# Transformer trunk with S5 layer, latent attention and modulated feed-forward blocks

A Trainium2 kernel in Tile, and a series of changes to it. Each change is traced through the code, then its result is given.

The kernel runs an S5 state-space layer with a gated output, a feed-forward block, latent attention and a second feed-forward block on a residual held transposed in `self.xT`. Each large product splits its float32 operands into high and low parts and accumulates three TensorE matmuls in a PSUM bank through `mm3`. A build-time clock, advanced by `tick`, decides where queued side work is traced: norm chains, modulation products and output stores are pushed by `later` and popped as matmuls advance the clock. `ada_jobs` forms the modulation columns in `self.mod` from streamed weight rows, using VectorE sums in a rotating `acc` buffer. Tile orders reads and writes of the same bytes, and PSUM tiles rotate through the slots that `banks` gives each tag.

## The inputs

The reference program's inputs, by name, type and shape:

~~~text
x: float32 [1, 512, 1024]
c: float32 [1, 1024]
positions: int32 [1, 512]
ada_w: float32 [2, 1024, 6144]
ada_b: float32 [2, 6144]
norm1_g: float32 [2, 1024]
norm2_g: float32 [2, 1024]
ffn_w_gate: float32 [2, 1024, 2816]
ffn_w_up: float32 [2, 1024, 2816]
ffn_w_down: float32 [2, 2816, 1024]
s5_lam_re: float32 [1, 64, 64]
s5_lam_im: float32 [1, 64, 64]
s5_log_dt: float32 [1, 64]
s5_b_re: float32 [1, 64, 64, 16]
s5_b_im: float32 [1, 64, 64, 16]
s5_c_re: float32 [1, 64, 16, 64]
s5_c_im: float32 [1, 64, 16, 64]
s5_d: float32 [1, 1024]
s5_w_glu: float32 [1, 1024, 1024]
s5_b_glu: float32 [1, 1024]
kv_ada_w: float32 [1024, 2048]
kv_ada_b: float32 [2048]
kv_norm_g: float32 [1024]
w_kv_a: float32 [1024, 288]
kv_a_norm_g: float32 [256]
w_kv_b: float32 [256, 2048]
k_nope_norm_g: float32 [64]
k_rope_norm_g: float32 [32]
mla_w_dq: float32 [1, 1024, 256]
mla_q_norm_g: float32 [1, 256]
mla_w_uq: float32 [1, 256, 1536]
mla_q_nope_norm_g: float32 [1, 64]
mla_q_rope_norm_g: float32 [1, 32]
mla_w_o: float32 [1, 1024, 1024]
~~~

## The kernel

This version passes the check below. Parts that the changes do not touch are left out, as marked.

~~~python
import heapq
import itertools
from contextlib import ExitStack
import numpy as np
import concourse.bass as bass
import concourse.tile as tile
from concourse import mybir
from concourse.masks import make_identity
F32 = mybir.dt.float32
F32R = mybir.dt.float32r
BF16 = mybir.dt.bfloat16
I32 = mybir.dt.int32
AF = mybir.ActivationFunctionType
ALU = mybir.AluOpType
AX = mybir.AxisListType
P = 128
D = 1024
S = 512
F = 2816
KT = D // P
FT = F // P
H = 16
NOPE = 64
ROPE = 32
VD = 64
QK = NOPE + ROPE
EPS = 1e-6
SCALE = float(np.float32(1.0 / np.sqrt(QK)))
MAGIC = 12582912.0
NEG = -1e30
SIN_C = [1.0, -1.66666666e-01, 8.33333188e-03, -1.98409588e-04, 2.75255616e-06, -2.38893151e-08]
COS_C = [1.0, -0.5, 4.16666651e-02, -1.38888676e-03, 2.47998825e-05, -2.71811842e-07]
EXP_C = [1.0, 0.5, 1.66666667e-01, 4.16666667e-02, 8.33333333e-03, 1.38888889e-03, 1.98412698e-04]
ARENA = 128
class Scratch:
    def __init__(self, trunk, kb):
        self.trunk, self.kb, self.tiles = trunk, kb, {}
    def tile(self, shape, dt, tag, name=None):
        if tag not in self.tiles:
            self.tiles[tag] = self.trunk.at(self.kb, shape, dt)
            self.kb += 4 * int(np.prod(shape[1:])) / 1024
        return self.tiles[tag]
class Trunk:
    def __init__(self, ctx, tc, io, out, dbg=None):
# ... lines 45 to 51 left out
        self.const = ctx.enter_context(tc.tile_pool(name="const", bufs=1))
        self.ring = ctx.enter_context(tc.tile_pool(name="ring", bufs=3))
        self.tmp = ctx.enter_context(tc.tile_pool(name="tmp", bufs=2))
        self.psum = None
        self.banks(ps=2, pb=2, ad=4)
        self.xT = self.const.tile([P, KT, S], F32, tag="xT", name="xT")
        self.ctx = ctx
    def name(self, s):
        self.n += 1
        return f"{s}_{self.n}"
    def banks(self, **split):
        if self.psum:
            self.psum.__exit__(None, None, None)
        self.split_ = split
        self.psum = self.tc.tile_pool(name=self.name("psum"), bufs=1, space=bass.MemoryType.PSUM, reuse_waits="tile")
        self.psum_ = self.psum.__enter__()
    def ps(self, tag="ps"):
        return self.psum_.tile([P, 512], F32, tag=tag, name=self.name(tag), bufs=self.split_[tag])
    def at(self, kb, shape, dt=F32):
        key = (kb, tuple(shape), str(dt))
        if key not in self.placed:
            nm = f"a{int(kb)}"
            self.placed[key] = self.nc.alloc_sbuf_tensor_at(self.name(nm), list(shape), dt,
                                                            offset=self.base + int(kb * 1024)).ap()
        return self.placed[key]
    def tiles(self, kb, n, dt=F32R):
        return [self.at(kb + 2 * k, [P, S], dt) for k in range(n)]
    def tick(self, us):
        self.clock += us
        while self.due and self.due[0][0] <= self.clock:
            heapq.heappop(self.due)[2]()
    def later(self, us, fn):
        heapq.heappush(self.due, (self.clock + us, next(self.order), fn))
    def chain(self, steps):
        left = list(steps)
        def go():
            left.pop(0)[1]()
            if left:
                self.later(left[0][0], go)
        self.later(left[0][0], go)
        return left
    def settle(self, left, n=0):
        while len(left) > n:
            self.clock = max(self.clock, self.due[0][0])
            heapq.heappop(self.due)[2]()
    def transpose(self, out, in_, ident):
        self.nc.tensor.transpose(out=out, in_=in_, identity=ident)
        self.tick(0.107)
    def cst(self, shape, dt=F32, name="c"):
        nm = self.name(name)
        return self.const.tile(shape, dt, tag=nm, name=nm)
    def dump(self, key, ap):
        if key in self.dbg:
            self.nc.sync.dma_start(out=self.dbg[key], in_=ap)
    def mul(self, eng, out, a, b):
        return eng.tensor_tensor(out=out, in0=a, in1=b, op=ALU.mult)
    def add(self, eng, out, a, b):
        eng.tensor_tensor(out=out, in0=a, in1=b, op=ALU.add)
    def sub(self, eng, out, a, b):
        eng.tensor_tensor(out=out, in0=a, in1=b, op=ALU.subtract)
    def poly(self, eng, out, x, coefs):
        eng.tensor_scalar(out=out, in0=x, scalar1=coefs[-1], scalar2=None, op0=ALU.mult)
        for c in reversed(coefs[1:-1]):
            eng.scalar_tensor_tensor(out=out, in0=out, scalar=c, in1=x, op0=ALU.add, op1=ALU.mult)
        eng.tensor_scalar(out=out, in0=out, scalar1=coefs[0], scalar2=None, op0=ALU.add)
    def expm1(self, pool, x, n, want_exp=True):
        v = self.nc.vector
        it = iter(range(9))
        t = lambda dt=F32: pool.tile([P, n], dt, tag=f"e{next(it)}", name=self.name("e"))
# ... lines 121 to 134 left out
    def sincos(self, pool, ang, n):
        v = self.nc.vector
        it = iter(range(9))
        t = lambda: pool.tile([P, n], F32, tag=f"sc{next(it)}", name=self.name("t"))
# ... lines 139 to 154 left out
    def rsqrt(self, pool, ss, n, inv_d, tag):
        v = self.nc.vector
        var = pool.tile([P, n], F32, tag=tag + "v", name=self.name("var"))
        sh = pool.tile([P, n], I32, tag=tag + "s", name=self.name("sh"))
        y = pool.tile([P, n], I32, tag=tag + "y", name=self.name("y"))
        t = pool.tile([P, n], F32, tag=tag + "t", name=self.name("t"))
# ... lines 161 to 169 left out
    def setup(self):
        nc, io = self.nc, self.io
        self.ident = self.cst([P, P], name="ident")
        make_identity(nc, self.ident)
        self.ones = self.cst([P, P], name="ones")
        nc.vector.memset(self.ones, 1.0)
        crow = self.at(124, [8, P])
        nc.scalar.dma_start(out=crow, in_=io["c"].rearrange("o (r p) -> (o r) p", p=P))
        self.csil = self.cst([P, 8], name="csil")
        pt = self.ps()
        nc.tensor.transpose(out=pt[:, 0:8], in_=crow, identity=self.ident[0:8, 0:8])
        nc.scalar.activation(out=self.csil, in_=pt[:, 0:8], func=AF.Silu)
        self.mod = self.cst([P, 112], name="mod")
        self.fold = self.cst([P, 32], name="fold")
        nc.vector.tensor_reduce(out=self.fold, in_=self.ident.rearrange("a (b i) -> a i b", i=32), axis=AX.X, op=ALU.add)
    def vectors(self, pool):
        nc, io = self.nc, self.io
        rows = pool.tile([P, P], F32, tag="rows_a", name="rows_a")
        at = 0
        for key, n in (("norm1_g", 16), ("norm2_g", 16), ("kv_norm_g", 8), ("s5_b_glu", 8), ("kv_a_norm_g", 2), ("mla_q_norm_g", 2)):
            ap = io[key]
            src = ap.rearrange("(r p) -> r p", p=P) if len(ap.shape) == 1 else ap.rearrange("l (r p) -> (l r) p", p=P)
            nc.sync.dma_start(out=rows[at:at + n], in_=src)
            at += n
        rows_b = pool.tile([P, P], F32, tag="rows_b", name="rows_b")
        nc.sync.dma_start(out=rows_b[0:96], in_=io["ada_b"].rearrange("l (r p) -> (l r) p", p=P))
        nc.sync.dma_start(out=rows_b[96:112], in_=io["kv_ada_b"].rearrange("(r p) -> r p", p=P))
        cols = self.cst([P, 52], name="cols_a")
        self.adab = self.cst([P, 112], name="cols_b")
        pt = self.ps()
        nc.tensor.transpose(out=pt[:, 0:52], in_=rows[0:52], identity=self.ident[0:52, 0:52])
        nc.tensor.transpose(out=pt[:, 128:240], in_=rows_b[0:112], identity=self.ident[0:112, 0:112])
        nc.vector.tensor_copy(out=cols, in_=pt[:, 0:52])
        nc.vector.tensor_copy(out=self.adab, in_=pt[:, 128:240])
        self.n1g, self.n2g = cols[:, 0:16], cols[:, 16:32]
        self.kvg, self.bglu = cols[:, 32:40], cols[:, 40:48]
        self.kvag, self.qg = cols[:, 48:50], cols[:, 50:52]
    def ada_jobs(self, jobs, w, new, ahead=3):
        nc, v = self.nc, self.nc.vector
        loads = [(src[k * P:(k + 1) * P, col0:col0 + n * P], n) for src, col0, at, n in jobs for k in range(KT)]
        tiles, ends = [], []
        def load():
            if loads:
                src, n = loads.pop(0)
                tiles.append(w(n))
                nc.sync.dma_start(out=tiles[-1], in_=src)
        def product(at, n, k):
            x = tiles.pop(0)
            if k == 0:
                self.acc_ = new(n)
            acc = self.acc_
            if k == 0:
                v.tensor_scalar(out=acc, in0=x, scalar1=self.csil[:, 0:1], scalar2=None, op0=ALU.mult)
            else:
                v.scalar_tensor_tensor(out=acc, in0=x, scalar=self.csil[:, k:k + 1], in1=acc, op0=ALU.mult, op1=ALU.add)
            load()
            if k == KT - 1:
                for a in range(0, n, 4):
                    t = self.tmp.tile([P, 16, 32], F32, tag="t1", name=self.name("at"))
                    v.transpose(out=t.rearrange("a b c -> a (b c)"), in_=acc[:, a * P:(a + 4) * P])
                    if not ends:
                        self.part_ = self.const.tile([P, 8, 4], F32, tag="part", name=self.name("part"), bufs=2)
                    o = at + a - (ends[0] if ends else at)
                    v.tensor_reduce(out=self.part_[:, o:o + 4].rearrange("a m b -> a (m b)"), in_=t, axis=AX.X, op=ALU.add)
                    ends.append(at + a)
                if len(ends) == 2:
                    self.later(3.0, flush)
        def flush():
            if not ends:
                return
            lo, n = ends[0], 4 * len(ends)
            ends.clear()
            pt = self.ps("st")[:, 0:n]
            with self.tc.issue_after(self.last_mm):
                for b in range(4):
                    nc.tensor.matmul(pt[32 * b:32 * b + 32], lhsT=self.fold, rhs=self.part_[:, 0:n, b], start=True, stop=True)
            self.add(v, self.mod[:, lo:lo + n], pt, self.adab[:, lo:lo + n])
        for _ in range(ahead):
            yield load
        for _, _, at, n in jobs:
            for k in range(KT):
                yield lambda at=at, n=n, k=k: product(at, n, k)
        yield flush
    def turned(self, x, half, t, u):
        g = self.nc.gpsimd
        both = lambda a: a.unsqueeze(1).to_broadcast([P, 2, 32])
        self.mul(g, t, x, x)
        self.add(g, u, t[:, 0], t[:, 1])
        self.mul(g, u, u, half)
        self.sub(g, u, half, u)
        self.mul(g, t, x, both(u))
        self.add(g, x, x, t)
    def powers(self, eng, x, t):
        eng.memset(x[:, 0, 0], 1.0)
        eng.memset(x[:, 0, 1], 0.0)
        for lo in (1, 2, 4):
            n = [P, lo, 2, 32]
            a = lambda i: x[:, lo:lo + 1, i:i + 1].to_broadcast(n)
            b, y = x[:, 1:1 + lo], x[:, 1 + lo:1 + 2 * lo]
            t1, t2 = (i[:, 0:lo] for i in t)
            self.mul(eng, t1, a(0), b)
            self.mul(eng, t2, a(1), b)
            self.sub(eng, y[:, :, 0], t1[:, :, 0], t2[:, :, 1])
            self.add(eng, y[:, :, 1], t1[:, :, 1], t2[:, :, 0])
    def s5(self, ada):
        nc, io, tc = self.nc, self.io, self.tc
        v, g = nc.vector, nc.gpsimd
        U0, W0, V0, S0, X0, M0 = 0, 16, 48, 80, 96, 112
        with ExitStack() as es:
            sp = es.enter_context(tc.tile_pool(name="s5c", bufs=1))
            early = Scratch(self, W0 + 24)
            t32 = lambda nm: early.tile([P, 32], F32, tag=nm)
            lam = early.tile([96, P], F32, tag="lam", name="lam")
            nc.sync.dma_start(out=lam[0:32].rearrange("a (b n) -> a b n", b=2),
                              in_=io["s5_lam_re"].rearrange("o (b a) n -> a (o b) n", b=2))
            nc.sync.dma_start(out=lam[32:64].rearrange("a (b n) -> a b n", b=2),
                              in_=io["s5_lam_im"].rearrange("o (b a) n -> a (o b) n", b=2))
            ldt = sp.tile([96, 2], F32, tag="ldt", name="ldt")
            nc.sync.dma_start(out=ldt[64:96], in_=io["s5_log_dt"].rearrange("o (b a) -> a (o b)", b=2))
            braw = self.at(U0, [32, 2, 2, 1024])
            nc.scalar.dma_start(out=braw[:, 0], in_=io["s5_b_re"].rearrange("o (b a) n p -> a (o b) (n p)", b=2))
            nc.scalar.dma_start(out=braw[:, 1], in_=io["s5_b_im"].rearrange("o (b a) n p -> a (o b) (n p)", b=2))
            pr = [self.ps("ad") for _ in range(4)]
            def ada_row(k, i):
                w = self.ring.tile([P, 1024], F32, tag="raw", name=self.name("adaw"), bufs=3)
# ... lines 295 to 313 left out
            lt = early.tile([P, 96], F32, tag="lt", name="lt")
# ... lines 315 to 321 left out
            ss = early.tile([P, 8], F32, tag="ss", name="ss")
            for r in range(8):
                junk = self.tmp.tile([P, 512], F32, tag="t1", name=self.name("junk"))
                nc.scalar.activation(out=junk, in_=xj[:, r], func=AF.Square, accum_out=ss[:, r:r + 1])
            pair = early.tile([P, P], F32, tag="pair", name="pair")
# ... lines 327 to 345 left out
            pw = sp.tile([P, 9, 2, 32], F32, tag="pw", name="pw")
            pw_r, pw_i = pw[:, :, 0], pw[:, :, 1]
            pw_s, pw_d = (sp.tile([P, 9, 32], F32, tag=n, name=n) for n in ("pw_s", "pw_d"))
# ... lines 349 to 366 left out
            pt = lambda n: [early.tile([P, 4, 2, 32], F32, tag=n + i) for i in "12"]
# ... lines 368 to 370 left out
            r8 = sp.tile([P, 32], F32, tag="r8", name="r8")
# ... lines 372 to 374 left out
            rr = [sp.tile([P, 8, 64], F32, tag=f"rr{i}", name=f"rr{i}") for i in range(2)]
# ... lines 376 to 379 left out
            one, far = (sp.tile([P, 9, 2, 32], F32, tag=n, name=n) for n in ("one", "far"))
            early.kb = V0 + 24
            tmp2, gt = [early.tile([P, 2, 32], F32, tag=n) for n in ("g1", "g2")], pt("gt")
            x = one[:, 1]
            a = early.tile([P, 2, 32], F32, tag="cs")
# ... lines 385 to 398 left out
            tn = lambda n: sp.tile([P, 9, 32], F32, tag=n, name=n)
# ... lines 400 to 418 left out
            self.acc = sp.tile([P, 1024], F32, tag="acc", name="acc")
            vrow = sp.tile([64, 3, 16], F32, tag="vrow", name="vrow")
            nc.scalar.dma_start(out=vrow[:, 0:2], in_=io["ada_b"][0, 0:2048].rearrange("(s a p) -> a s p", s=2, p=16))
            nc.scalar.dma_start(out=vrow[:, 2], in_=io["norm1_g"][0].rearrange("(a p) -> a p", p=16))
            vrep = early.tile([64, 3, 8, 16], F32, tag="vrep", name="vrep")
# ... lines 424 to 426 left out
            for i in range(3):
                nc.tensor.transpose(out=pm[:, i * 64:(i + 1) * 64], in_=vrep[:, i].rearrange("a r p -> a (r p)"),
                                    identity=self.ident[0:64, 0:64])
            vec = sp.tile([P, 3, 32, 2], F32, tag="vec", name="vec")
            nc.scalar.copy(out=vec.rearrange("a s g b -> a s b g"), in_=pm[:, 0:192].rearrange("a (s b g) -> a s b g", s=3, b=2))
            sel = sp.tile([P, 16], F32, tag="sel", name="sel")
            nc.vector.tensor_reduce(out=sel, in_=self.ident.rearrange("a (r p) -> a p r", p=16), axis=AX.X, op=ALU.add)
            bd = [self.at(M0 + 4 * i, [P, 32, 32]) for i in range(2)]
            for b, t in zip((b_r, b_i), bd):
# ... lines 436 to 438 left out
            drow = early.tile([32, 2, 16], F32, tag="drow", name="drow")
            nc.scalar.dma_start(out=drow, in_=io["s5_d"].rearrange("o (b a p) -> a (o b) p", b=2, p=16))
            pd = self.ps()
            nc.tensor.transpose(out=pd[0:32, 0:32], in_=drow.rearrange("a b p -> a (b p)"), identity=self.ident[0:32, 0:32])
            eye = early.tile([32, 16], F32, tag="eye", name="eye")
            self.add(v, eye, self.ident[0:32, 0:16], self.ident[0:32, 16:32])
            dcol = early.tile([32, 32], F32, tag="dcol", name="dcol")
            nc.scalar.copy(out=dcol, in_=pd[0:32, 0:32])
            dsk = self.tmp.tile([32, 32, 16], F32, tag="sums", name="dsk", bufs=1)
            self.mul(g, dsk, dcol.unsqueeze(2).to_broadcast([32, 32, 16]), eye.unsqueeze(1).to_broadcast([32, 32, 16]))
            def residual(ft, q):
                px = self.ps("pb")
                for j in range(4):
                    nc.tensor.transpose(out=px[:, j * P:(j + 1) * P], in_=xj[:, q * 4 + j, ft * P:(ft + 1) * P], identity=self.ident)
                dst = self.xT.rearrange("a (b f) (c q j) -> a f q b c j", b=2, q=2, j=4)[:, ft, q]
                for b in range(2):
                    nc.scalar.copy(out=dst[:, b], in_=px.rearrange("a (j b c) -> a b c j", j=4, b=2)[:, b])
# ... lines 456 to 459 left out
            for q in range(8):
                gs = slice(q * 4, q * 4 + 4)
                here = slice(q % 2 * 4, q % 2 * 4 + 4)
                n = [P, 4, 8, 16]
                tab = lambda t, lo: t[:, lo:lo + 8, gs].rearrange("a r g -> a g r").unsqueeze(3).to_broadcast(n)
                rev = lambda t: t[:, 8:0:-1, gs].rearrange("a r g -> a g r").unsqueeze(3).to_broadcast(n)
                mat = lambda t: t[:, gs].unsqueeze(2).to_broadcast(n)
# ... lines 467 to 473 left out
                for i, src in enumerate((k3, k12[:, 1])):
                    pq = self.ps()
                    for j in range(4):
                        done = nc.tensor.transpose(out=pq[:, j * P:(j + 1) * P], in_=src[:, j].rearrange("a r p -> a (r p)"),
                                                   identity=self.ident)
                    copied = nc.scalar.copy(out=ww[q // 2][:, i, here].rearrange("a g n -> a (g n)"), in_=pq)
                with tc.issue_after(done.ins):
                    if q % 2 == 0:
                        row = ada_row(6 + q // 4, q // 2 % 2)
                    residual(q // 2, q % 2)
                with tc.issue_after(copied.ins):
                    nc.scalar.activation(out=xn[:, :, q], in_=xj[:, q].rearrange("a (g p) -> a g p", p=16), func=AF.Copy,
                                         scale=rs[:, q:q + 1])
                kt = self.tmp.tile([P, 4, 8, 16], F32, tag="t0", name=self.name("kt"))
                v_r, v_i = vv[q // 2][:, 0, here], vv[q // 2][:, 1, here]
                with tc.issue_after(turn.ins):
                    self.mul(g, v_r, mat(c_s), tab(pw_r, 0))
                    self.mul(g, v_i, mat(c_r), tab(pw_d, 0))
                    self.mul(g, kt, mat(c_i), tab(pw_s, 0))
                self.sub(g, v_i, v_i, v_r)
                self.sub(g, v_r, v_r, kt)
            dp = es.enter_context(tc.tile_pool(name="s5d", bufs=1, space=bass.MemoryType.DRAM))
            kk = [self.at(X0 + 8 * i, [32, 8, 15, 16]) for i in range(2)]
            tt = [sp.tile([P, 8, 2, 8, 16], F32, tag="tt", name="tt")] + [self.at(W0 + 8 * q, [P, 8, 2, 8, 16]) for q in range(1, 4)]
            def kernels(q):
                k = kk[q % 2]
                if q < 2:
                    v.memset(k[:, :, 0:7], 0.0)
                for h in range(2):
                    pk = self.ps("pb")
                    for j in range(4):
                        o = pk[0:32, j * P:(j + 1) * P]
                        for i in range(2):
                            nc.tensor.matmul(o, lhsT=bd[i][:, q * 8 + h * 4 + j], rhs=vv[q][:, i, h * 4 + j].rearrange("a r p -> a (r p)"),
                                             start=(i == 0), stop=(i == 1))
                    nc.scalar.copy(out=k[:, h * 4:h * 4 + 4, 7:15].rearrange("a g r p -> a g (r p)"),
                                   in_=pk[0:32].rearrange("a (g x) -> a g x", g=4))
                self.add(v, k[:, :, 7], k[:, :, 7], dsk[:, q * 8:q * 8 + 8])
                kd = dp.tile([8, 2, 16, 15, 16], F32, tag=f"kd{q}", name=f"kd{q}")
                nc.sync.dma_start(out=kd.rearrange("g b p w c -> (b p) g (w c)"), in_=k.rearrange("a g w c -> a g (w c)"))
                for r in range(8):
                    nc.sync.dma_start(out=tt[q][r * 16:(r + 1) * 16].rearrange("p g b i c -> p (g b) (i c)"),
                                      in_=kd[:, :, :, 7 - r:15 - r].rearrange("g b p w c -> p (g b) (w c)"))
            sgu = sp.tile([P, 2, 32, 2], F32, tag="sgu", name="sgu")
            for i in range(2):
                for h in range(2):
                    big = self.at(U0 + 8 + h * 2, [P, 32, 16])
                    self.mul(v, big, pr[2 * i + h].rearrange("a (g p) -> a g p", p=16), sel.unsqueeze(1).to_broadcast([P, 32, 16]))
                    v.tensor_reduce(out=sgu[:, i, :, h], in_=big, axis=AX.X, op=ALU.add)
            f3 = lambda t: t.rearrange("a g b -> a (g b)")
            self.add(v, f3(sgu[:, 0]), f3(sgu[:, 0]), f3(vec[:, 0]))
            self.add(v, f3(sgu[:, 1]), f3(sgu[:, 1]), f3(vec[:, 1]))
            v.scalar_tensor_tensor(out=f3(sgu[:, 1]), in0=f3(sgu[:, 1]), scalar=1.0, in1=f3(vec[:, 2]), op0=ALU.add, op1=ALU.mult)
            for _ in range(3):
                next(ada)()
            kernels(0)
            u = self.at(U0, [P, 32, 2, 64])
            for q in range(8):
                pu = self.ps("ad")
                for j in range(4):
                    nc.tensor.transpose(out=pu[:, j * P:(j + 1) * P], in_=xn[:, q * 4 + j].rearrange("a r p -> a (r p)"),
                                        identity=self.ident)
                us = u[:, q * 4:(q + 1) * 4].rearrange("a g b c -> a (g b) c")
                mv = [sgu[:, i, q * 4:(q + 1) * 4].rearrange("a g b -> a (g b)").unsqueeze(2).to_broadcast([P, 8, 64])
                      for i in range(2)]
                if q % 2:
                    for j in range(8):
                        gb = [sgu[:, i, q * 4 + j // 2, j % 2:j % 2 + 1] for i in range(2)]
                        nc.scalar.activation(out=us[:, j], in_=pu[:, j * 64:(j + 1) * 64], func=AF.Identity, scale=gb[1], bias=gb[0])
                else:
                    self.mul(v, us, pu.rearrange("a (g c) -> a g c", c=64), mv[1])
                    self.add(v, us, us, mv[0])
            sb = [self.at(W0, [P, 2, 8, P]), sp.tile([P, 2, 8, P], F32, tag="tt", name="sb")]
            turns = [[sp.tile([P, 8, 64], F32, tag=t, name=t) for t in ("tc", "ts")],
                     [self.at(S0 + 12 + 2 * i, [P, 8, 64]) for i in range(2)]]
            def sums(q):
# ... lines 550 to 555 left out
                k1, k2 = (self.tmp.tile([P, 8, 64], F32, tag="t1", name=self.name("k")) for _ in range(2))
# ... lines 557 to 570 left out
                m1, m2 = (self.tmp.tile([P, 8, 64], F32, tag="t1", name=self.name("m")) for _ in range(2))
# ... lines 572 to 659 left out
    def wsplit(self, shape, src, dst=None):
        nc = self.nc
        raw = self.ring.tile(shape, F32, tag="raw", name=self.name("raw"), bufs=3)
        wh, wl = dst or [self.wring.tile(shape, F32R, tag=t, name=self.name(t)) for t in ("wh", "wl")]
# ... lines 664 to 668 left out
    def wblock(self, w, k0, nk, m0, mw=P, dst=None):
        return self.wsplit([P, nk, mw], w[k0 * P:(k0 + nk) * P, m0:m0 + mw].rearrange("(k p) m -> p k m", p=P), dst)
    def mm3(self, out, lhs, rhs, start, stop):
        mm = self.nc.tensor.matmul
        mm(out, lhsT=lhs[0], rhs=rhs[0], start=start, stop=False)
        mm(out, lhsT=lhs[0], rhs=rhs[1], start=False, stop=False)
        self.last_mm = mm(out, lhsT=lhs[1], rhs=rhs[0], start=False, stop=stop).ins
        self.tick(3 * max(0.107, rhs[0].shape[-1] * 0.000422))
    def split(self, hi, lo, src):
        self.nc.scalar.copy(out=hi, in_=src)
        self.nc.vector.tensor_tensor(out=lo, in0=src, in1=hi.bitcast(F32), op=ALU.subtract)
    def product(self, out, blocks, act, sl):
        at, n = 0, sum(b[0].shape[1] for b in blocks)
        for wh, wl in blocks:
            for k in range(wh.shape[1]):
                hi, lo = act(at)
                self.mm3(out, (wh[:, k], wl[:, k]), (hi[:, sl], lo[:, sl]), at == 0, at == n - 1)
                at += 1
    HALVES = (slice(0, 256), slice(256, 512))
    ALL = slice(0, 512)
    def square(self, m, sl):
        nc = self.nc
        n = sl.stop - sl.start
        if m == 0:
            if sl.start == 0:
                self.sums = self.tmp.tile([P, S], F32, tag="sums", name=self.name("sums"), bufs=1)
            nc.scalar.activation(out=self.sums[:, sl], in_=self.xT[:, m, sl], func=AF.Square)
            return
        sq = self.tmp.tile([P, n], F32, tag="t1", name=self.name("sq"))
        nc.scalar.activation(out=sq, in_=self.xT[:, m, sl], func=AF.Square)
        self.add(nc.vector, self.sums[:, sl], self.sums[:, sl], sq)
    def norm(self, sl, parts):
# ... lines 701 to 704 left out
        def rms():
# ... lines 706 to 711 left out
            st["diag"] = self.tmp.tile([P, n, P], F32, tag="diag", name=self.name("diag"), bufs=1)
            for t in range(n):
                nc.vector.tensor_scalar(out=st["diag"][:, t], in0=self.ident, scalar1=r[:, t:t + 1], scalar2=None, op0=ALU.mult)
        def spread():
            st["rb"] = st["ps"][:, 0:w]
            nc.tensor.matmul(st["rb"], lhsT=self.ones, rhs=st["diag"].rearrange("a t p -> a (t p)"), start=True, stop=True)
        return self.chain([(1.7, rms), (3.1, spread)] + [(0.3 if i == 0 else 0.68, lambda f=f: f(st["rb"])) for i, f in enumerate(parts)])
    def gain(self, g, scale):
        t = self.cst([P, 8], name="sg")
        self.nc.vector.scalar_tensor_tensor(out=t, in0=scale, scalar=1.0, in1=g, op0=ALU.add, op1=ALU.mult)
        return t
    def modulate(self, sg, shift, hi, lo, sl):
        nc, v = self.nc, self.nc.vector
        def part(k, rb):
            t = self.tmp.tile([P, sl.stop - sl.start], F32, tag="t0", name=self.name("xs"))
# ... lines 727 to 731 left out
    def residual(self, m, src, gate, sl):
        self.nc.vector.scalar_tensor_tensor(out=self.xT[:, m, sl], in0=src, scalar=gate[:, m:m + 1], in1=self.xT[:, m, sl],
                                            op0=ALU.mult, op1=ALU.add)
    def outputs(self, blocks, act, done, tail, between):
        for m in range(KT - tail):
            pt = self.ps()
            self.product(pt, blocks(m), act, self.ALL)
            done(m, pt, self.ALL)
        last = [(m, self.ps()) for m in range(KT - tail, KT)]
        for h, sl in enumerate(self.HALVES):
            for m, pt in last:
                self.product(pt[:, sl], blocks(m), act, sl)
                done(m, pt[:, sl], sl)
            between(h)
# ... lines 746 to 755 left out
        def more():
            if one():
                self.later(every, more)
        def rest():
            while one():
                pass
        self.later(start, more)
        return rest
    def glu(self, between, extra):
# ... lines 765 to 770 left out
        def done(m, pt, sl):
            t = self.tmp.tile([P, sl.stop - sl.start], F32, tag="t0", name=self.name("sg"))
            nc.scalar.activation(out=t, in_=pt, func=AF.Sigmoid, bias=self.bglu[:, m:m + 1])
            nc.vector.tensor_tensor(out=t, in0=t, in1=self.gel[:, m, sl], op=ALU.mult)
            self.residual(m, t, gate, sl)
            self.square(m, sl)
        rest = self.spread_out(extra, 0.5, 1.5, lambda: (self.last_raw,))
        def after(h):
            if h == 0:
                rest()
            between(h)
        def blocks(m):
            dst = [self.at(32 + 8 * m + 4 * i, [P, KT, P], F32R) for i in range(2)] if m < 2 else None
            return [self.wblock(self.io["s5_w_glu"][0], 0, KT, m * P, P, dst)]
        self.outputs(blocks, lambda k: (hi[k], lo[k]), done, 6, after)
    PLACES = ((48, 64, 0, 80), (0, 16, 32, 76))
    def ffn_in(self, l):
        o = l * 48
        hi, lo = (self.tiles(kb, KT) for kb in self.PLACES[l][0:2])
        sg = []
        def part(h):
            if not sg:
                sg.append(self.gain(self.n2g[:, l * 8:(l + 1) * 8], self.mod[:, o + 32:o + 40]))
            sl = self.HALVES[h]
            self.norms[h] = self.norm(sl, self.modulate(sg[0], self.mod[:, o + 24:o + 32], hi, lo, sl))
        return part
    def ffn(self, l, done, between, extra=()):
        nc, io = self.nc, self.io
        hi, lo, ah, al = (self.tiles(kb, n) for kb, n in zip(self.PLACES[l], (KT, KT, FT, FT)))
        act = lambda k: (hi[k], lo[k])
        rest = self.spread_out(extra, 24.0, 1.8, lambda: (self.last_raw, self.last_mod))
        def after(h):
            if h == 0:
                rest()
            between(h)
        for m0 in [0] + list(range(2, FT)):
            ms = (0, 1) if m0 == 0 else (m0,)
            bl = [[self.wblock(io[w][l], 0, KT, m * P) for w in ("ffn_w_gate", "ffn_w_up")] for m in ms]
            pp = [[self.ps(), self.ps()] for m in ms]
            for h, sl in enumerate(self.HALVES if m0 == 0 else (self.ALL,)):
                if m0 == 0:
                    self.settle(self.norms[h])
                for i in range(len(ms)):
                    for b, pt in zip(bl[i], pp[i]):
                        self.product(pt[:, sl], [b], act, sl)
            for i, m in enumerate(ms):
                t = self.tmp.tile([P, S], F32, tag="t0", name=self.name("si"))
                nc.scalar.activation(out=t, in_=pp[i][0], func=AF.Silu)
                nc.vector.tensor_tensor(out=t, in0=t, in1=pp[i][1], op=ALU.mult)
                self.split(ah[m], al[m], t)
        blocks = lambda m: [self.wblock(io["ffn_w_down"][l], k0, nk, m * P) for k0, nk in ((0, 8), (8, 8), (16, 6))]
        gate = self.mod[:, l * 48 + 40:l * 48 + 48]
        def fin(m, pt, sl):
            self.residual(m, pt, gate, sl)
            done(m, sl)
        self.outputs(blocks, lambda k: (ah[k], al[k]), fin, 2 if l else 3, after)
    def emit_out(self, m, sl):
        self.later(1.5, lambda: self.emit(m, sl))
    def emit(self, m, sl):
        nc = self.nc
        pt = self.ps("st")
        w = sl.stop - sl.start
        with self.tc.issue_after(self.last_mm):
            for t in range(w // P):
                nc.tensor.transpose(out=pt[:, t * P:(t + 1) * P], in_=self.xT[:, m, sl.start + t * P:sl.start + (t + 1) * P],
                                    identity=self.ident)
        o = self.tmp.tile([P, w // P, P], F32, tag="t1", name=self.name("o"))
        nc.scalar.copy(out=o.rearrange("a t p -> a (t p)"), in_=pt[:, 0:w])
        nc.sync.dma_start(out=self.out[0, sl, m * P:(m + 1) * P].rearrange("(t p) f -> p t f", p=P), in_=o)
    def rope_tables(self, pool):
        nc, io, v = self.nc, self.io, self.nc.vector
        pi = pool.tile([P, 4], I32, tag="pi", name="pi")
        nc.sync.dma_start(out=pi, in_=io["positions"].rearrange("o (t p) -> p (o t)", p=P))
        pf = pool.tile([P, 4], F32, tag="pf", name="pf")
        v.tensor_copy(out=pf, in_=pi)
        inv = (np.float32(1.0) / (np.float32(10000.0) ** (np.arange(0, ROPE, 2, dtype=np.float32) / np.float32(ROPE)))).astype(np.float32)
        it = pool.tile([P, 16], F32, tag="inv", name="inv")
        for j in range(16):
            v.memset(it[:, j:j + 1], float(inv[j]))
        ang = pool.tile([P, 4, 16], F32, tag="rang", name="rang")
# ... lines 851 to 853 left out
    def rope_gains(self, pool, g, cs):
        gb = pool.tile([P, ROPE], F32, tag=self.name("rg"), name=self.name("rg"))
        self.nc.sync.dma_start(out=gb, in_=g.partition_broadcast(P))
        out = []
        for i, j in ((0, 0), (1, 1), (1, 0), (0, 1)):
            t = self.cst([P, 4, 16], name="rt")
            self.mul(self.nc.vector, t, cs[i], gb[:, j * 16:(j + 1) * 16].unsqueeze(1).to_broadcast([P, 4, 16]))
            out.append(t)
        return out
    def rotate(self, eng, tabs, x, y, nh, ts=slice(0, 4)):
# ... lines 864 to 867 left out
        for y_, p, q, op in ((y1, a, b, self.sub), (y2, c, e, self.add)):
            t1 = self.tmp.tile(n, F32, tag="t1", name=self.name("ro"))
            t2 = self.tmp.tile(n, F32, tag="t1", name=self.name("ro"))
            self.mul(eng, t1, x1, p)
            self.mul(eng, t2, x2, q)
            op(eng, y_, t1, t2)
    def mla_setup(self):
        nc, io, v = self.nc, self.io, self.nc.vector
        with self.tc.tile_pool(name="mla_t", bufs=1) as pool:
# ... lines 877 to 889 left out
    OT = [(64 + 4 * i, 66 + 4 * i) for i in range(4)] + [(120, 122), (124, 126), (80, 82), (84, 86)]
    def mla_in(self):
        nc, io, v = self.nc, self.io, self.nc.vector
        sm = self.sm = self.ctx.enter_context(self.tc.tile_pool(name="mla_s", bufs=1))
# ... lines 894 to 898 left out
        self.krope = sm.tile([P, 4, 1, ROPE], F32, tag="krope", name="krope")
        ws = []
        def weights():
            dst = [self.at(kb, [P, 3, 288], F32R) for kb in (44, 124)]
            ws.append([self.wblock(io["w_kv_a"], k0, n, 0, 288, d) for k0, n, d in ((0, 3, dst), (3, 3, None), (6, 2, None))])
            ws.append([self.wblock(io["mla_w_dq"][0], k0, 4, 0, 256) for k0 in (0, 4)])
        def latent(h, i, ss):
            hi, lo, width = ((kh, kl, 288), (qh, ql, 256))[i]
            for t in range(2):
# ... lines 908 to 914 left out
                junk = self.tmp.tile([P, 256], F32, tag="t1", name=self.name("junk"))
                nc.scalar.activation(out=junk, in_=pt[:, 0:256], func=AF.Square, accum_out=ss[:, i, t:t + 1])
                if i == 0:
                    junk = self.tmp.tile([P, ROPE], F32, tag="t1", name=self.name("junk"))
                    nc.scalar.activation(out=junk, in_=pt[:, 256:288], func=AF.Square, accum_out=ss[:, 2, t:t + 1])
                nc.scalar.copy(out=raws[i][:, 2 * h + t], in_=pt[:, 0:width])
        def finish(h, ss):
# ... lines 922 to 942 left out
            def rope():
                kr = self.krope[:, ts]
                self.rotate(nc.gpsimd, self.k_tabs, raws[0][:, ts, 256:288].unsqueeze(2), kr, 1, ts)
                self.mul(nc.gpsimd, kr, kr, st["r"][:, 4:6].unsqueeze(2).unsqueeze(3).to_broadcast([P, 2, 1, ROPE]))
            return self.chain([(1.0, scale), (3.5, lambda: turn(0)), (0.5, lambda: turn(1)), (0.1, rope)])
        def part(h):
            sl = self.HALVES[h]
            if h:
# ... lines 951 to 953 left out
        def latents():
            done = []
            for h in range(2):
                ss = sm.tile([P, 3, 2], F32, tag="ss_l", name=self.name("ss_l"), bufs=2)
# ... lines 958 to 965 left out
    def mla(self, done, between):
        nc, io = self.nc, self.io
        self.vals = [[self.at(96 + 12 * i + 6 * j, [P, 4, 2, 192], F32R) for j in range(2)] for i in range(2)]
        for x in self.vals[0] + self.vals[1]:
            nc.scalar.activation(out=x[:, :, :, 64:128].rearrange("a t r c -> a (t r) c"),
                                 in_=self.ident[:, 0:64].unsqueeze(1).to_broadcast([P, 8, 64]), func=AF.Copy, scale=0.0)
        self.ktm, self.qtm = self.at(52, [P, 4, 4, QK]), self.at(58, [P, 4, 4, QK])
        self.heads = [[[self.at(8 * h + 4 * i + 2 * j, [QK, S], F32R) for j in range(2)] for i in range(2)] for h in range(4)]
        self.probs = [self.at(32 + 5 * i, [P, 1280]) for i in range(2)]
        self.pts = [[self.at(kb + j * w / 256, [P, w], F32R) for j in range(2)] for kb, w in ((42, 512), (46, 384), (49, 384))]
        oT = [[self.at(kb[j], [P, S], F32R) for kb in self.OT] for j in range(2)]
        lat = self.latents()
        self.settle(lat[1])
        self.banks(ps=6, po=2)
        self.project(0)
        for h in range(2):
            self.settle(lat[h])
            if h:
                self.rope_k()
            for t in (2 * h, 2 * h + 1):
                self.project_k(0, t)
        self.norm_k(self.nc.vector)
        for t in range(4):
            self.project_q(0, t)
        self.last = self.norm_q(nc.vector)
        warm = self.sm.tile([P, 4], F32, tag="warm", name="warm")
        with self.tc.issue_after(self.last_act.ins):
            nc.scalar.activation(out=warm, in_=self.ones[:, 0:4], func=AF.Exp)
        for i in range(2):
            for h in range(4):
                self.turn(h, i)
        p = None
        for n in range(17):
            q, h = divmod(n, 4)
            before = p
            if n < 16:
                p, sums = self.scores(h, n)
                self.scale(p, sums)
            if n:
                pieces = self.spread(before)
            if n and h:
                self.fill(q + 1, h)
            if n:
                if n % 2:
                    po = self.ps("po")
                self.weigh(n - 1, po, pieces, oT)
            if not h:
                self.fill(q + 1, h)
        gate = self.mod[:, 64:72]
        def fin(m, pt, sl):
            self.residual(m, pt, gate, sl)
            done(m, sl)
        self.banks(ps=6, st=2)
        self.outputs(lambda m: [self.wblock(io["mla_w_o"][0], 0, KT, m * P)], lambda k: (oT[0][k], oT[1][k]), fin, 6, between)
# ... lines 1020 to 1036 left out
    def project(self, q):
        io = self.io
        self.wkv = self.wblock(io["w_kv_b"], 0, 2, q * 512, 512)
        self.wq = self.wblock(io["mla_w_uq"][0], 0, 2, q * 384, 384)
        self.hss = self.sm.tile([P, 3, 4, 4], F32, tag="hss", name=self.name("hss"), bufs=2)
    def project_k(self, q, t):
# ... lines 1043 to 1048 left out
        sk = self.tmp.tile([P, 4, NOPE], F32, tag="t1", name=self.name("sk"))
# ... lines 1050 to 1054 left out
    def project_q(self, q, t):
# ... lines 1056 to 1060 left out
        sq = self.tmp.tile([P, 4, QK], F32, tag="t1", name=self.name("sq"))
# ... lines 1062 to 1065 left out
    def rope_k(self):
        self.nc.gpsimd.tensor_copy(out=self.ktm[:, :, :, NOPE:QK], in_=self.krope.to_broadcast([P, 4, 4, ROPE]))
    def norm_k(self, eng):
        r = self.rsqrt(self.sm, self.hss[:, 0].rearrange("a t h -> a (t h)"), 16, 1.0 / NOPE, "hk")
        kn = self.ktm.rearrange("a t h c -> a (t h) c")[:, :, 0:NOPE]
        self.mul(eng, kn, kn, r.unsqueeze(2).to_broadcast([P, 16, NOPE]))
    def norm_q(self, eng):
# ... lines 1073 to 1079 left out
        rot = self.tmp.tile([P, 4, 4, ROPE], F32, tag="t0", name=self.name("rot"))
# ... lines 1081 to 1091 left out
    OFF = (0, 128, 384, 768)
    def scores(self, h, n):
# ... lines 1094 to 1096 left out
        mn, su = (self.sm.tile([P, 4], F32, tag=t, name=self.name(t), bufs=3) for t in ("mn", "su"))
# ... lines 1098 to 1109 left out
    def scale(self, p, su):
        rc = self.sm.tile([P, 4], F32, tag="rc", name=self.name("rc"), bufs=3)
# ... lines 1112 to 1116 left out
    PIECES = ((0,), (1,), (2, 3))
# ... lines 1118 to 1130 left out
    def weigh(self, n, po, pieces, oT):
        (vh, vl), hh = self.vals[n // 4 % 2], n % 2
        cols = slice(hh * 64, hh * 64 + P)
        for kts, (hi, lo) in zip(self.PIECES, pieces):
            a = 0
            for k in kts:
                w = (4 - k) * P
                self.mm3(po[:, k * P:S], (vh[:, k, n % 4 // 2, cols], vl[:, k, n % 4 // 2, cols]), (hi[:, a:a + w], lo[:, a:a + w]),
                         hh == 0 and k == 0, hh == 1 and k == 3)
                a += w
        if hh:
            self.split(oT[0][n // 2], oT[1][n // 2], po)
    def run(self):
# ... lines 1144 to 1146 left out
        first, then = [(a0, 16 * P, 16, 8)], [(a0, at * P, at, 8) for at in (24, 32)]
        later = [(a0, at * P, at, 4) for at in (40, 44)] + [(kv, 4 * i * P, 96 + 4 * i, 4) for i in range(4)]
        later += [(a1, 4 * i * P, 48 + 4 * i, 4) for i in range(12)]
        end = self.s5(self.ada_jobs(first, lambda n: self.ring.tile([P, n * P], F32, tag="raw", name=self.name("adaw"), bufs=3),
                              lambda n: self.acc))
        self.banks(ps=6, st=2)
        self.wring = self.ctx.enter_context(self.tc.tile_pool(name="wring", bufs=4, reuse_waits="tile"))
        buf, acc = itertools.cycle((80, 84, 88)), itertools.cycle((92, 76))
        end()
        with self.tc.issue_after(self.s5_last.ins):
            self.mla_setup()
        self.glu(self.ffn_in(0), self.ada_jobs(then, lambda n: self.at(next(buf), [P, n * P]), lambda n: self.at(next(acc), [P, n * P])))
        self.dump("x1", self.xT)
        mla_part = []
        def to_mla(h):
            if not mla_part:
                mla_part.append(self.mla_in())
            mla_part[0](h)
        buf, acc = itertools.cycle((124, 126)), itertools.cycle((44, 46))
        self.ffn(0, self.square, to_mla, self.ada_jobs(later, lambda n: self.at(next(buf), [P, n * P]), lambda n: self.at(next(acc), [P, n * P]), 2))
        self.dump("x2", self.xT)
        self.mla(self.square, self.ffn_in(1))
        self.dump("x3", self.xT)
        self.ffn(1, self.emit_out, lambda h: None)
        self.tick(2.0)
        self.psum.__exit__(None, None, None)
_INS = ["x", "c", "positions", "ada_w", "ada_b", "norm1_g", "norm2_g", "ffn_w_gate", "ffn_w_up", "ffn_w_down",
        "s5_lam_re", "s5_lam_im", "s5_log_dt", "s5_b_re", "s5_b_im", "s5_c_re", "s5_c_im", "s5_d", "s5_w_glu", "s5_b_glu",
        "kv_ada_w", "kv_ada_b", "kv_norm_g", "w_kv_a", "kv_a_norm_g", "w_kv_b", "k_nope_norm_g", "k_rope_norm_g",
        "mla_w_dq", "mla_q_norm_g", "mla_w_uq", "mla_q_nope_norm_g", "mla_q_rope_norm_g", "mla_w_o"]
def kernel(**inputs):
# ... lines 1178 to 1181 left out
    for name in _INS:
        a = np.ascontiguousarray(inputs[name])
        arrays[f"in_{name}"] = a
        io[name] = nc.dram_tensor(f"in_{name}", a.shape, mybir.dt.from_np(a.dtype), kind="ExternalInput").ap()
    out = nc.dram_tensor("out_x", (1, S, D), F32, kind="ExternalOutput").ap()
    with tile.TileContext(nc, schedule_with_timeline_sim=True) as tc:
        with ExitStack() as ctx:
            Trunk(ctx, tc, io, out).run()
    r = run_bass_kernel_spmd(nc, [arrays], core_ids=[0])
    return r.results[0]["out_x"]
~~~

## The check

Each version is built for the chip and then run in the instruction-level simulator with its race detector on. The run must end, and the outputs must be finite and agree with the reference within bounds. A version can fail by a data race (a PSUM bank conflict among them), a semaphore race, a deadlock, NaN or inf, wrong values, a read of memory that it has not written, or a refusal by the build. The simulator fills memory that was never written with NaN and refuses most reads of bytes that still belong to an earlier tile. Tile gives a tile its slot at its first write; tiles of one tag take their slots in the order in which the code first writes them, while other ready work may be reordered; a deadlock over slots is found when the kernel is built.

## Change 1, to the kernel above

~~~diff
--- before.py
+++ after.py
@@ -173,15 +173,13 @@
         make_identity(nc, self.ident)
         self.ones = self.cst([P, P], name="ones")
         nc.vector.memset(self.ones, 1.0)
-        crow = self.at(124, [8, P])
+        crow = self.cst([8, P], name="crow")
         nc.scalar.dma_start(out=crow, in_=io["c"].rearrange("o (r p) -> (o r) p", p=P))
         self.csil = self.cst([P, 8], name="csil")
         pt = self.ps()
         nc.tensor.transpose(out=pt[:, 0:8], in_=crow, identity=self.ident[0:8, 0:8])
         nc.scalar.activation(out=self.csil, in_=pt[:, 0:8], func=AF.Silu)
         self.mod = self.cst([P, 112], name="mod")
-        self.fold = self.cst([P, 32], name="fold")
-        nc.vector.tensor_reduce(out=self.fold, in_=self.ident.rearrange("a (b i) -> a i b", i=32), axis=AX.X, op=ALU.add)
     def vectors(self, pool):
         nc, io = self.nc, self.io
         rows = pool.tile([P, P], F32, tag="rows_a", name="rows_a")
@@ -216,6 +214,8 @@
         def product(at, n, k):
             x = tiles.pop(0)
             if k == 0:
+                while len(ends) > 1:
+                    flush()
                 self.acc_ = new(n)
             acc = self.acc_
             if k == 0:
@@ -224,32 +224,26 @@
                 v.scalar_tensor_tensor(out=acc, in0=x, scalar=self.csil[:, k:k + 1], in1=acc, op0=ALU.mult, op1=ALU.add)
             load()
             if k == KT - 1:
-                for a in range(0, n, 4):
-                    t = self.tmp.tile([P, 16, 32], F32, tag="t1", name=self.name("at"))
-                    v.transpose(out=t.rearrange("a b c -> a (b c)"), in_=acc[:, a * P:(a + 4) * P])
-                    if not ends:
-                        self.part_ = self.const.tile([P, 8, 4], F32, tag="part", name=self.name("part"), bufs=2)
-                    o = at + a - (ends[0] if ends else at)
-                    v.tensor_reduce(out=self.part_[:, o:o + 4].rearrange("a m b -> a (m b)"), in_=t, axis=AX.X, op=ALU.add)
-                    ends.append(at + a)
-                if len(ends) == 2:
-                    self.later(3.0, flush)
+                ends.append(lambda: end(at, n, acc))
+                self.later(6.0, flush)
+        def end(at, n, acc):
+            pt = self.ps("st")
+            with self.tc.issue_after(self.last_mm):
+                for m in range(n):
+                    nc.tensor.matmul(pt[:, m:m + 1], lhsT=acc[:, m * P:(m + 1) * P], rhs=self.ones[:, 0:1], start=True, stop=True)
+            v.tensor_tensor(out=self.mod[:, at:at + n], in0=pt[:, 0:n], in1=self.adab[:, at:at + n], op=ALU.add)
         def flush():
-            if not ends:
-                return
-            lo, n = ends[0], 4 * len(ends)
-            ends.clear()
-            pt = self.ps("st")[:, 0:n]
-            with self.tc.issue_after(self.last_mm):
-                for b in range(4):
-                    nc.tensor.matmul(pt[32 * b:32 * b + 32], lhsT=self.fold, rhs=self.part_[:, 0:n, b], start=True, stop=True)
-            self.add(v, self.mod[:, lo:lo + n], pt, self.adab[:, lo:lo + n])
+            if ends:
+                ends.pop(0)()
         for _ in range(ahead):
             yield load
         for _, _, at, n in jobs:
             for k in range(KT):
                 yield lambda at=at, n=n, k=k: product(at, n, k)
-        yield flush
+        def last():
+            while ends:
+                flush()
+        yield last
     def turned(self, x, half, t, u):
         g = self.nc.gpsimd
         both = lambda a: a.unsqueeze(1).to_broadcast([P, 2, 32])
@@ -1168,7 +1162,6 @@
         self.mla(self.square, self.ffn_in(1))
         self.dump("x3", self.xT)
         self.ffn(1, self.emit_out, lambda h: None)
-        self.tick(2.0)
         self.psum.__exit__(None, None, None)
 _INS = ["x", "c", "positions", "ada_w", "ada_b", "norm1_g", "norm2_g", "ffn_w_gate", "ffn_w_up", "ffn_w_down",
         "s5_lam_re", "s5_lam_im", "s5_log_dt", "s5_b_re", "s5_b_im", "s5_c_re", "s5_c_im", "s5_d", "s5_w_glu", "s5_b_glu",
~~~

The change forms the modulation columns with matmuls of `acc` against `self.ones`, queues each as an `end` closure, moves `crow` to the const pool, and removes `self.fold` and the closing `self.tick(2.0)`. Two things are to be checked: whether every `end` reads its `acc` before `new` hands that buffer out again, and whether every `emit` queued by `emit_out` runs before `self.psum.__exit__`.

`acc` alternates between two buffers, through `itertools.cycle((92, 76))` in `glu` and `itertools.cycle((44, 46))` in `ffn(0)`. At `k == 0`, `while len(ends) > 1:` runs before `self.acc_ = new(n)`. When a buffer comes round, only the previous job, which holds the other buffer, can still be in `ends`. The matmuls that read the returning buffer are already traced, so Tile orders the new write after them, and this place holds.

`emit_out` only calls `self.later(1.5, lambda: self.emit(m, sl))`, and queued work is popped by `tick` or `settle`. In `ffn(1)` the tail is 2, so the last `fin` has `m` = 7 and `sl` = 256:512. The `m` = 6 emit is popped earlier, during the 22 `mm3` calls of 0.324 for `m` = 7.

After that last `fin`, `after(1)` skips `rest()` and calls `lambda h: None`. Both functions return and `self.psum.__exit__` follows, with nothing advancing the clock. The closure stays in `self.due`, its transposes, copy and DMA are never traced, and a 256 by 128 block of `out` is left unwritten, which the simulator holds as NaN.

Verdict: it produces NaN or inf.

Result: the version produced NaN or inf.

~~~text
output 0 (1, 512, 1024): relative error nan (under 2e-2 is asked for); farthest at (0, 256, 896): nan for 13.378082275390625; 32768 of 524288 elements are not finite
~~~

## Change 2, to the kernel above

~~~diff
--- before.py
+++ after.py
@@ -224,26 +224,17 @@
                 v.scalar_tensor_tensor(out=acc, in0=x, scalar=self.csil[:, k:k + 1], in1=acc, op0=ALU.mult, op1=ALU.add)
             load()
             if k == KT - 1:
-                for a in range(0, n, 4):
-                    t = self.tmp.tile([P, 16, 32], F32, tag="t1", name=self.name("at"))
-                    v.transpose(out=t.rearrange("a b c -> a (b c)"), in_=acc[:, a * P:(a + 4) * P])
-                    if not ends:
-                        self.part_ = self.const.tile([P, 8, 4], F32, tag="part", name=self.name("part"), bufs=2)
-                    o = at + a - (ends[0] if ends else at)
-                    v.tensor_reduce(out=self.part_[:, o:o + 4].rearrange("a m b -> a (m b)"), in_=t, axis=AX.X, op=ALU.add)
-                    ends.append(at + a)
-                if len(ends) == 2:
-                    self.later(3.0, flush)
+                ends.append(lambda: end(at, n, acc))
+                self.later(6.0, flush)
+        def end(at, n, acc):
+            pt = self.ps("st")
+            with self.tc.issue_after(self.last_mm):
+                for m in range(n):
+                    nc.tensor.matmul(pt[:, m:m + 1], lhsT=acc[:, m * P:(m + 1) * P], rhs=self.ones[:, 0:1], start=True, stop=True)
+            v.tensor_tensor(out=self.mod[:, at:at + n], in0=pt[:, 0:n], in1=self.adab[:, at:at + n], op=ALU.add)
         def flush():
-            if not ends:
-                return
-            lo, n = ends[0], 4 * len(ends)
-            ends.clear()
-            pt = self.ps("st")[:, 0:n]
-            with self.tc.issue_after(self.last_mm):
-                for b in range(4):
-                    nc.tensor.matmul(pt[32 * b:32 * b + 32], lhsT=self.fold, rhs=self.part_[:, 0:n, b], start=True, stop=True)
-            self.add(v, self.mod[:, lo:lo + n], pt, self.adab[:, lo:lo + n])
+            if ends:
+                ends.pop(0)()
         for _ in range(ahead):
             yield load
         for _, _, at, n in jobs:
~~~

The change replaces the VectorE transpose, reduction and `self.fold` matmuls with matmuls of `acc` against a column of `self.ones`, queued as closures in `ends` that `flush` pops singly. Two things are to be checked: whether each `acc` keeps its job's sums until its `end` matmuls read them, and whether every closure in `ends` runs before its `self.mod` columns are read.

`then` holds two jobs, and `itertools.cycle((92, 76))` gives each its own buffer. In `ffn(0)` a buffer of `(44, 46)` returns nine steps after its job's `k == 7` product. At 1.8 or more per step that is over 16 on `self.clock`, against `self.later(6.0, flush)`, so the reads are traced first. The Trainium skill's PSUM page says a first matmul clears written bits, not data, so the single-column products keep each other's columns.

`ffn_in(0)` reads `self.mod` columns 32 to 39 directly after `rest()` in `glu`. Before that `rest()`, 16 `mm3` calls tick 0.648 and 48 tick 0.324. After three loads, step 11 ends the first job on half-width call 25, at 18.47. Its flush, due at 24.47, is popped on call 44 of 48. `rest()` then finishes the second job, and the yielded `flush` pops its closure, the only one left.

In `ffn(0)`, 147 steps of about 1.945 from 24.0 end near 309, before `rest()` near 321. The final `flush` again finds one closure. Columns 40 to 47, which `fin` of `ffn(0)` first reads after 240, come from its first two jobs, whose closures are popped before 70.

Verdict: it passes the check.

Result: the version passed the check.

## Change 3, on top of change 2

~~~diff
--- before.py
+++ after.py
@@ -173,15 +173,13 @@
         make_identity(nc, self.ident)
         self.ones = self.cst([P, P], name="ones")
         nc.vector.memset(self.ones, 1.0)
-        crow = self.at(124, [8, P])
+        crow = self.cst([8, P], name="crow")
         nc.scalar.dma_start(out=crow, in_=io["c"].rearrange("o (r p) -> (o r) p", p=P))
         self.csil = self.cst([P, 8], name="csil")
         pt = self.ps()
         nc.tensor.transpose(out=pt[:, 0:8], in_=crow, identity=self.ident[0:8, 0:8])
         nc.scalar.activation(out=self.csil, in_=pt[:, 0:8], func=AF.Silu)
         self.mod = self.cst([P, 112], name="mod")
-        self.fold = self.cst([P, 32], name="fold")
-        nc.vector.tensor_reduce(out=self.fold, in_=self.ident.rearrange("a (b i) -> a i b", i=32), axis=AX.X, op=ALU.add)
     def vectors(self, pool):
         nc, io = self.nc, self.io
         rows = pool.tile([P, P], F32, tag="rows_a", name="rows_a")
@@ -216,6 +214,8 @@
         def product(at, n, k):
             x = tiles.pop(0)
             if k == 0:
+                while len(ends) > 1:
+                    flush()
                 self.acc_ = new(n)
             acc = self.acc_
             if k == 0:
@@ -816,15 +816,12 @@
             done(m, sl)
         self.outputs(blocks, lambda k: (ah[k], al[k]), fin, 2 if l else 3, after)
     def emit_out(self, m, sl):
-        self.later(1.5, lambda: self.emit(m, sl))
-    def emit(self, m, sl):
         nc = self.nc
-        pt = self.ps("st")
+        pt = self.ps()
         w = sl.stop - sl.start
-        with self.tc.issue_after(self.last_mm):
-            for t in range(w // P):
-                nc.tensor.transpose(out=pt[:, t * P:(t + 1) * P], in_=self.xT[:, m, sl.start + t * P:sl.start + (t + 1) * P],
-                                    identity=self.ident)
+        for t in range(w // P):
+            nc.tensor.transpose(out=pt[:, t * P:(t + 1) * P], in_=self.xT[:, m, sl.start + t * P:sl.start + (t + 1) * P],
+                                identity=self.ident)
         o = self.tmp.tile([P, w // P, P], F32, tag="t1", name=self.name("o"))
         nc.scalar.copy(out=o.rearrange("a t p -> a (t p)"), in_=pt[:, 0:w])
         nc.sync.dma_start(out=self.out[0, sl, m * P:(m + 1) * P].rearrange("(t p) f -> p t f", p=P), in_=o)
@@ -1159,7 +1156,6 @@
         self.mla(self.square, self.ffn_in(1))
         self.dump("x3", self.xT)
         self.ffn(1, self.emit_out, lambda h: None)
-        self.tick(2.0)
         self.psum.__exit__(None, None, None)
 _INS = ["x", "c", "positions", "ada_w", "ada_b", "norm1_g", "norm2_g", "ffn_w_gate", "ffn_w_up", "ffn_w_down",
         "s5_lam_re", "s5_lam_im", "s5_log_dt", "s5_b_re", "s5_b_im", "s5_c_re", "s5_c_im", "s5_d", "s5_w_glu", "s5_b_glu",
~~~

The change makes `emit_out` transpose and store at once through a `ps` bank, drops `self.tick(2.0)` and `self.fold`, moves `crow` to the const pool, and flushes older `ends` before `new`. Two things are to be checked: whether the `ps` slots rotate without deadlock beside the accumulators `outputs` holds, and whether no work queued by `later` still needs the removed tick.

`self.banks(ps=6, st=2)` in `mla` gives `ps` six slots. For `m` = 0 to 5 in `ffn(1)`, `residual` on VectorE frees the product tile and `nc.scalar.copy` frees the emit tile, and neither needs a later `ps` tile. In the tail the first writes are product 6, emit 6, product 7, emit 7, then the second-half emits of 6 and 7. The second-half products write tiles that already own slots. Six tiles fill six slots, so none has to wait for a slot that `last` holds, and the earlier `ps` tiles, those of `m` = 0 to 5, have readers that can all finish. No circle forms.

`emit_out` now traces its transposes, copy and DMA when called, after `residual` wrote `self.xT`, so it queues nothing. In `ffn(1)`, `extra` is `()`, so `more`, due at 24.0, has no step to run. `self.settle(self.norms[h])` empties the norm chains at `m0 == 0`. The `mm3` calls of `ffn(1)` advance the clock by more than 300, so a `flush` queued 6.0 ahead in `ffn(0)` is popped long before the end.

Verdict: it passes the check.

Result: the version passed the check.
